# A change to a kernel

A Trainium2 kernel in Tile. Each change is traced through the code before it is run; then its result is given, and at the end why.

## The inputs

From the reference program:

~~~python
D_MODEL = 1024
BATCH = 1
SEQ = 256
DEPTH = 2
MIX_WIDTH = D_MODEL
ATTN_WIDTH = MIX_WIDTH // 2
HGRN_WIDTH = MIX_WIDTH - ATTN_WIDTH
HEAD_DIM = 64
N_ATTN_HEADS = ATTN_WIDTH // HEAD_DIM
HGRN_EXPAND = 64
N_HGRN_HEADS = HGRN_WIDTH // HGRN_EXPAND
HGRN_VDIM = HGRN_WIDTH // N_HGRN_HEADS
DILATED_PATTERNS = ((128, 1), (512, 4), (2048, 16))
ATTN_BLOCK = 128
HGRN_CHUNK = 64
ROPE_THETA = 10000.0
N_EXPERTS = 16
N_GROUPS = 4
EXPERTS_PER_GROUP = N_EXPERTS // N_GROUPS
TOP_K = 2
D_FF_EXPERT = 512
RMS_EPS = 1e-6
IN_COLS = 3 * ATTN_WIDTH + 4 * HGRN_WIDTH
kernel_name = 'hybrid_dilated_attn_hgrn2_grouped_moe_adaln'
_drawn_inputs = setup_inputs
def setup_inputs(seed: int = 0) -> dict:
    key = jax.random.key(seed)
    ks = jax.random.split(key, 16)
    D, E, F = D_MODEL, N_EXPERTS, D_FF_EXPERT
    offsets = jax.random.randint(ks[2], (BATCH, 1), 0, 1024, dtype=jnp.int32)
    positions = (offsets + jnp.arange(SEQ, dtype=jnp.int32)[None, :]).astype(jnp.int32)
    return {
        'x': jax.random.normal(ks[0], (BATCH, SEQ, D), jnp.float32),
        'c': jax.random.normal(ks[1], (BATCH, D), jnp.float32),
        'positions': positions,
        'w_in': jax.random.normal(ks[3], (DEPTH, D, IN_COLS), jnp.float32) * D ** -0.5,
        'w_out': jax.random.normal(ks[4], (DEPTH, MIX_WIDTH, D), jnp.float32) * MIX_WIDTH ** -0.5,
        'attn_norm': 1.0 + 0.05 * jax.random.normal(ks[5], (DEPTH, ATTN_WIDTH), jnp.float32),
        'hgrn_norm': 1.0 + 0.05 * jax.random.normal(ks[6], (DEPTH, HGRN_WIDTH), jnp.float32),
        'lb_params': 0.5 * jax.random.normal(ks[7], (DEPTH, HGRN_WIDTH), jnp.float32),
        'ada_w': jax.random.normal(ks[8], (DEPTH, D, 6 * D), jnp.float32) * (0.5 * D ** -0.5),
        'ada_b': 0.02 * jax.random.normal(ks[9], (DEPTH, 6 * D), jnp.float32),
        'w_router': jax.random.normal(ks[10], (D, E), jnp.float32) * D ** -0.5,
        'b_router': 0.01 * jax.random.normal(ks[11], (E,), jnp.float32),
        'w_gate': jax.random.normal(ks[12], (DEPTH, E, D, F), jnp.float32) * D ** -0.5,
        'w_up': jax.random.normal(ks[13], (DEPTH, E, D, F), jnp.float32) * D ** -0.5,
        'w_down': jax.random.normal(ks[14], (DEPTH, E, F, D), jnp.float32) * F ** -0.5,
        'final_norm': 1.0 + 0.05 * jax.random.normal(ks[15], (D,), jnp.float32),
    }
def setup_inputs(seed=0):
    import zlib
    import numpy as np
    out = dict(_drawn_inputs(seed))
    spreads = {}
    factors = {'hgrn_norm': 2.862, 'lb_params': 4.71}
    for name, (base, spread) in spreads.items():
        noise = np.random.default_rng([zlib.crc32(name.encode()), seed]).standard_normal(out[name].shape)
        drawn = base * np.exp(spread * noise) if base else spread * noise
        out[name] = __import__('jax').numpy.asarray(drawn.astype(out[name].dtype))
    for name, factor in factors.items():
        out[name] = (out[name] * factor).astype(out[name].dtype)
    return out
~~~

## The kernel

This version passes the check below. Parts that the changes do not touch are left out, as marked.

~~~python
from contextlib import ExitStack
import concourse.bass as bass
import concourse.tile as tile
from concourse import mybir
from concourse._compat import with_exitstack
F32 = mybir.dt.float32
I32 = mybir.dt.int32
F32R = mybir.dt.float32r
AF = mybir.ActivationFunctionType
ALU = mybir.AluOpType
AX = mybir.AxisListType
P = 128
D = 1024
S = 256
L = 2
NE = 16
FF = 512
EPS = 1e-6
BIG = 1000.0
SHARES = ((96, 32), (96, 32), (96, 32), (64, 64), (64, 64), (64, 64), (64, 64))
MIX_SLOTS = 8
MOE_EXTRA = 7
HOLD_FROM = 7
SPLIT_BUFS = 4
TWO_PI = 6.283185307179586
C_ID = 0
C_ONE = 128
C_INVF = 256
C_EARLY = 288
C_BIAS = 288
C_U = 672
C_IOTA = 800
C_LM = 1056
C_LO = 1504
C_UP = 1520
C_KEY = 1536
C_NUM = 1552
C_CAP = 1568
C_POW = 1584
C_N = 1600
class Ring:
    def __init__(self, tc, pool, nslots):
        self.nc = tc.nc
        self.free = []
        self.extra = set()
        self.bound = 0
        self.gate = 0
        self.hold = False
        self.specs = []
        self.issued = []
        self.n_issued = 0
        self.count = 0
        self.add(pool, nslots)
    def add(self, pool, n, extra=False):
        for _ in range(n):
            key = (pool, f"w{self.count}")
            self.count += 1
            self.free.append(key)
            if extra:
                self.extra.add(key)
    def pump(self):
        while self.n_issued < len(self.specs) and not self.hold:
            keys = [k for k in self.free if self.n_issued < self.bound or k not in self.extra]
            if not keys or self.n_issued >= self.gate:
                break
            key = keys[0]
            self.free.remove(key)
            pool, tag = key
            label, width, src = self.specs[self.n_issued]
            t = pool.tile([P, 2048], F32, tag=tag, name=f"{tag}_{self.n_issued}")
            v = t.rearrange("p (a b) -> p a b", b=width)
            self.nc.sync.dma_start(v, src() if callable(src) else src)
            self.issued.append((key, label, v))
            self.n_issued += 1
    def drop_extra(self):
        assert all(k in self.free for k in self.extra)
        self.free = [k for k in self.free if k not in self.extra]
        self.extra = set()
    def take(self, label):
        for i, (key, lab, v) in enumerate(self.issued):
            if lab == label:
                del self.issued[i]
                return key, v
        raise KeyError(label)
    def release(self, key):
        self.free.append(key)
        self.pump()
HF, HQ, AQ, AK, AV, HI, HG = 4, 3, 0, 1, 2, 5, 6
@with_exitstack
def tile_trunk(ctx: ExitStack, tc: tile.TileContext, x, c, positions, w_in, w_out, attn_norm,
# ... lines 91 to 93 left out
    pe, ve, ac, gp = nc.tensor, nc.vector, nc.scalar, nc.gpsimd
    cp = ctx.enter_context(tc.tile_pool(name="cp", bufs=1))
    mp = ctx.enter_context(tc.tile_pool(name="mp", bufs=1))
    wp = ctx.enter_context(tc.tile_pool(name="wp", bufs=1))
    pp = ctx.enter_context(tc.tile_pool(name="pp", bufs=2, space=bass.MemoryType.PSUM))
    ps_n = [0]
    def psum(tag):
        ps_n[0] += 1
        return pp.tile([P, 512], F32, tag=tag, name=f"{tag}_{ps_n[0]}")
    ring = Ring(tc, wp, MIX_SLOTS)
    lp = ctx.enter_context(tc.tile_pool(name="lp", bufs=1))
    def spec8(label, src):
        v = src.rearrange("(p j) f -> p j f", j=8)
        return [(label + (h,), 512, v[:, 4 * h:4 * h + 4, :]) for h in range(2)]
    def spec4(label, src, perm):
        v = src.rearrange(perm, p=P)
        return [(label + (h,), 1024, v[:, 2 * h:2 * h + 2, :]) for h in range(2)]
    def add_ada(l, b):
        ring.specs += spec8(("ada", l, b), ada_w[l, :, b * 512:(b + 1) * 512])
    ORDER = (HF, HQ, AQ, AK, AV, HI, HG)
    ADA_AFTER = {HF: ((1, 4),), HQ: (), AQ: ((1, 5),), AK: ((1, 6),), AV: ((1, 7),), HI: ((1, 8),), HG: ((1, 9),)}
    COL_AFTER = {HF: (), HQ: (), AQ: (0,), AK: (1,), AV: (2,), HI: (3,), HG: ()}
    expert = {}
    def expert_spec(nm, w, l, g, i, h):
        def src():
            if g == 0:
                v = w[l, i]
            else:
                v = w[l, bass.ds(expert[l](g, i), 1)].rearrange("o a b -> (o a) b")
            if nm == "d":
                return v.rearrange("(p j) d -> p j d", j=4)[:, 2 * h:2 * h + 2, :]
            return v.rearrange("(p j) f -> p j f", j=8)[:, 4 * h:4 * h + 4, :]
        return ((nm, l, g, i, h), 1024 if nm == "d" else 512, src)
# ... lines 127 to 150 left out
    cs = cp.tile([P, C_N], F32, name="cs")
    X = cp.tile([P, 2, D], F32, name="X")
    cT = cp.tile([P, 8], F32, name="cT")
    brow = cp.tile([P, 512], F32, name="brow")
    posi = cp.tile([P, 2], I32, name="posi")
    wr = cp.tile([P, 8, NE], F32, name="wr")
    br = cp.tile([P, NE], F32, name="br")
    prow = cp.tile([32, P], F32, name="prow")
    pcol = cp.tile([P, 24], F32, name="pcol")
# ... lines 160 to 174 left out
    ring.pump()
    sy.dma_start(cs[:, C_EARLY:C_N], cst[:, C_EARLY:C_N])
    sy.dma_start(wr, w_router.rearrange("(p j) e -> p j e", j=8))
    with nc.allow_non_contiguous_dma(reason="small parameter columns"):
        sy.dma_start(br, b_router[None, :].to_broadcast([P, NE]))
    ring.gate = gates[0]
    lbp = pcol[:, 0:8].rearrange("p (l g) -> p l g", l=L)
    gains = pcol[:, 8:24].rearrange("p (k l g) -> p k l g", k=2, l=L)
    ident = cs[:, C_ID:C_ID + 128]
    abias = cs[:, C_BIAS:C_BIAS + 384]
    umat = cs[:, C_U:C_U + 128]
    ones = cs[:, C_ONE:C_ONE + 128]
    iota = cs[:, C_IOTA:C_IOTA + 256]
    invf = cs[:, C_INVF:C_INVF + 32]
    lm = cs[:, C_LM:C_LM + 448].bitcast(I32).rearrange("p (l t) -> p l t", l=7)
    lo4 = cs[:, C_LO:C_LO + 16].rearrange("p (i j) -> p i j", j=4)
    up4 = cs[:, C_UP:C_UP + 16].rearrange("p (i j) -> p i j", j=4)
    keyc = cs[:, C_KEY:C_KEY + 16]
    num = cs[:, C_NUM:C_NUM + 16]
    caps = cs[:, C_CAP:C_CAP + 16]
    pow2 = cs[:, C_POW:C_POW + 16]
    mhalf = cp.tile([P, 4], F32, name="mhalf")
    gp.memset(mhalf, -0.5)
    cact = cp.tile([P, 8], F32, name="cact")
    cz = cp.tile([P, 8, 32], F32, name="cz")
    gp.memset(cz, 0.0)
    ac.activation(cact, cT, AF.Sigmoid)
    ve.tensor_tensor(cact, cact, cT, op=ALU.mult)
    ve.tensor_copy(cz[:, :, 0], cact)
    lb = cp.tile([P, L, 4], F32, name="lb")
    oml = cp.tile([P, L, 4], F32, name="oml")
    def lower_bounds():
        pst = psum("mm")
        pe.transpose(pst[:, 0:24], prow[0:24, :], ident[0:24, 0:24])
        ve.tensor_copy(pcol, pst[:, 0:24])
        tmp4 = cp.tile([P, 4], F32, name="tmp4")
        mx4 = cp.tile([P, 4], F32, name="mx4")
# ... lines 212 to 223 left out
    cosf = cp.tile([P, 2, 64], F32, name="cosf")
    sinf = cp.tile([P, 2, 64], F32, name="sinf")
    def rope_tables():
        posf = cp.tile([P, 2], F32, name="posf")
        ang = cp.tile([P, 2, 32], F32, name="ang")
        kk = cp.tile([P, 2, 32], F32, name="kk")
        ve.tensor_copy(posf, posi)
        for tt in range(2):
            ve.tensor_scalar(ang[:, tt, :], invf, posf[:, tt:tt + 1], None, op0=ALU.mult)
        magic = 12582912.0
        ve.tensor_scalar(kk, ang, 1.0 / TWO_PI, magic, op0=ALU.mult, op1=ALU.add)
        ve.tensor_scalar(kk, kk, magic, None, op0=ALU.subtract)
        for cc in (6.28125, 0.0019350051879882812, 3.019916050561733e-07):
            ve.scalar_tensor_tensor(ang, kk, -cc, ang, op0=ALU.mult, op1=ALU.add)
# ... lines 238 to 240 left out
        ac.activation(kk, ang, AF.Sin, scale=0.5)
        ve.tensor_tensor(kk, kk, kk, op=ALU.mult)
        ve.tensor_scalar(cosf[:, :, 0:32], kk, -2.0, 1.0, op0=ALU.mult, op1=ALU.add)
        ve.tensor_copy(cosf[:, :, 32:64], cosf[:, :, 0:32])
        ve.tensor_scalar(sinf[:, :, 0:32], sinf[:, :, 32:64], -1.0, None, op0=ALU.mult)
    mcol = cp.tile([P, 2, 8], F32, name="mcol")
    modB = {}
    ssum = cp.tile([P, 4], F32, name="ssum")
    rstd = cp.tile([P, 4], F32, name="rstd")
    def rsqrt_of(dst, src, n):
        gp.tensor_scalar(dst, src, 1.0 / n, EPS, op0=ALU.mult, op1=ALU.add)
        gp.tensor_tensor(dst, dst, mhalf[:, :dst.shape[1]], op=ALU.pow)
    def ada_rows(l, b, tag):
        ps = psum(tag)
        for r in range(2):
            key, w = ring.take(("ada", l, b, r))
            for t in range(4):
                pe.matmul(ps[32 * t:32 * t + 32, :], cz[:, r * 4 + t, :], w[:, t, :], start=(r == 0), stop=(r == 1),
                          tile_position=(0, 32 * t))
            ring.release(key)
        acc = mp.tile([P, 512], F32, tag="acc", name=f"acc{l}_{b}")
        k = l * 12 + b
        ve.scalar_tensor_tensor(acc, brow, ident[:, k:k + 1], ps, op0=ALU.mult, op1=ALU.add)
        return acc
    def ada_init(l, b, tag, eng):
        acc = mp.tile([P, 512], F32, tag=tag, name=f"{tag}{l}_{b}")
        k = l * 12 + b
        eng.tensor_scalar(acc, brow, ident[:, k:k + 1], None, op0=ALU.mult)
        return acc
    def ada_rows_ve(l, b):
        acc = ada_init(l, b, "accn", ve)
        for r in range(2):
            key, w = ring.take(("ada", l, b, r))
            for t in range(4):
                j = r * 4 + t
                ve.scalar_tensor_tensor(acc, w[:, t, :], cact[:, j:j + 1], acc, op0=ALU.mult, op1=ALU.add)
                if t == 3:
                    ring.release(key)
                yield
        ada_col(b, acc, "at")
        yield
    def ada_rows_ap(l, b, out):
        acc = ada_init(l, b, "acc", gp)
        for r in range(2):
            key, w = ring.take(("ada", l, b, r))
            for t in range(4):
                j = r * 4 + t
                ac.activation(w[:, t, :], w[:, t, :], AF.Copy, scale=cact[:, j:j + 1])
                gp.tensor_tensor(acc, acc, w[:, t, :], op=ALU.add)
                if t == 3:
                    ring.release(key)
                yield
        out.append(acc)
    def ada_col(b, acc, tag):
        pst = psum(tag)
        w, half = b // 2, b % 2
        av = acc.rearrange("k (m e) -> k m e", e=8)
        hs = slice(64 * half, 64 * half + 64)
        for j in range(8):
            pe.matmul(pst[hs, j:j + 1], av[:, :, j], ones[:, 0:1], start=True, stop=True,
                      tile_position=(0, 64 * half))
        ve.tensor_scalar(mcol[hs, w, :], pst[hs, 0:8], float(w), None, op0=ALU.add)
    def ada_cols(l):
        prev = None
        for b in range(4):
            acc = ada_rows(l, b, "at")
            if prev is not None:
                ada_col(*prev, "mm")
            prev = (b, acc)
        ada_col(*prev, "mm")
    def ada_block(l, b, pool, on_pe):
        w, half = b // 2 - 2, b % 2
        if half == 0:
            modB[w] = pool.tile([P, D], F32, tag=f"mod{w % 3}", name=f"mod{w}_{l}")
        if on_pe:
            acc = ada_rows(l, b, "at")
            yield
        else:
            box = []
            yield from ada_rows_ap(l, b, box)
            acc = box[0]
        ps = psum("at")
        pe.matmul(ps, ones, acc, start=True, stop=True)
        dst = modB[w][:, half * 512:(half + 1) * 512]
        if w == 2:
            ve.tensor_scalar(dst, ps, 1.0, None, op0=ALU.add)
        else:
            ac.activation(dst, ps, AF.Copy)
        yield
    def rms_stat(junk, tt):
        ac.activation(junk, X[:, tt, :], AF.Square, accum_out=ssum[:, tt:tt + 1])
        rsqrt_of(rstd[:, tt:tt + 1], ssum[:, tt:tt + 1], D)
    def rms_hat(dst, tt):
        rms_stat(dst[:, tt, :], tt)
        ac.activation(dst[:, tt, :], X[:, tt, :], AF.Copy, scale=rstd[:, tt:tt + 1])
    halves = ((0, 64, 0), (64, 128, 1))
    def mixing(l, sp, carry):
        xh = mp.tile([P, 2, D], F32, tag="h", name=f"xh{l}")
        pss = [psum(t) for t in ("tr", "tr", "hg", "hg")]
        for tt in range(2):
            rms_hat(xh, tt)
            for j in range(8):
                o = (j % 2) * 256 + tt * 128
                pe.transpose(pss[j // 2][:, o:o + 128], xh[:, tt, j::8], ident)
        if l == 0:
            rope_tables()
            lower_bounds()
            ada_cols(0)
        F = sp.tile([P, 4, S], F32, tag="F", name="F")
        K = sp.tile([P, 4, S], F32, tag="K", name="K")
        Q = sp.tile([P, 4, 2, S], F32, tag="Q", name="Q")
        VG = mp.tile([P, 2048], F32, tag="h", name=f"VG{l}")
        Vh = VG[:, 0:1024].rearrange("p (t e) -> p t e", t=2)
        G = VG[:, 1024:2048].rearrange("p (g t) -> p g t", g=4)
        V = sp.tile([P, 2, 512], F32, tag="V", name="V")
        QT = sp.tile([P, 4, 2, S], F32, tag="QT", name="QT")
        KT = sp.tile([P, 4, S], F32, tag="KT", name="KT")
        ST0 = sp.tile([P, 8, S], F32, tag="ST0", name="ST0")
        ST1 = sp.tile([P, 8, P], F32, tag="ST1", name="ST1")
# ... lines 360 to 364 left out
        pieces = [(("in", l, b, h), j, 0, j == 3) for b in ORDER for h in range(2) for j in range(4)]
        pieces += [(("out", l, 0, h), j, c0, j == 1 and c0 == 512) for h in range(2) for j in range(2) for c0 in (0, 512)]
        pieces += [(("out", l, 1, h), j, c0, j == 1 and c0 == 512) for c0 in (0, 512) for h in range(2) for j in range(2)]
        held = {}
        n_split = [0]
        def split_next():
# ... lines 371 to 377 left out
            key, wt = held[lab]
            src = wt[:, j, c0:c0 + 512]
            hi = lp.tile([P, 512], F32R, tag="whi", bufs=SPLIT_BUFS, name="whi")
            lo = lp.tile([P, 512], F32R, tag="wlo", bufs=SPLIT_BUFS, name="wlo")
            ac.activation(hi, src, AF.Copy)
            (gp if i % 3 == 2 else ve).tensor_tensor(lo, src, hi.bitcast(F32), op=ALU.subtract)
            splits.append((hi, lo))
            if last:
                ring.release(key)
        def next_split(ahead=True):
            if not splits:
                split_next()
            r = splits.pop(0)
            if ahead:
                split_next()
            return r
        for _ in range(SPLIT_BUFS - 1):
            split_next()
        hH = lp.tile([P, 8, S], F32R, tag="hH", name="hH")
        hL = lp.tile([P, 8, S], F32R, tag="hL", name="hL")
        for j in range(8):
            ps = pss[j // 2][:, (j % 2) * 256:(j % 2) * 256 + 256]
            if j % 2 == 0:
                t32 = lp.tile([P, 2, S], F32, tag="rt1", bufs=2, name="t32")
# ... lines 402 to 406 left out
        def mm3(ps, aH, aL, bH, bL, first, last):
            pe.matmul(ps, aH, bH, start=first, stop=False)
            pe.matmul(ps, aH, bL, start=False, stop=False)
            pe.matmul(ps, aL, bH, start=False, stop=last)
        def chan_major():
            pss = [psum("mm"), psum("mm")]
            for j in range(8):
                hi, lo = next_split()
                for cg in range(4):
                    cc = slice(cg * 128, (cg + 1) * 128)
                    o = pss[cg // 2][:, (cg % 2) * 256:(cg % 2) * 256 + 256]
                    mm3(o, hi[:, cc], lo[:, cc], hH[:, j, :], hL[:, j, :], j == 0 and cg % 2 == 0, j == 7 and cg % 2 == 1)
                if j < 7:
                    yield None
            yield [ps.rearrange("p (i t) -> p i t", i=2) for ps in pss]
        def tok_major():
            pss = [psum("mm"), psum("mm")]
            for j in range(8):
                hi, lo = next_split()
                for tt in range(2):
                    tk = slice(tt * 128, (tt + 1) * 128)
                    mm3(pss[tt], hH[:, j, tk], hL[:, j, tk], hi, lo, j == 0, j == 7)
                if j < 7:
                    yield None
            yield pss
        def rotary_store(pss, which):
            raws = []
            for tt in range(2):
                t1 = lp.tile([P, 8, 64], F32, tag="rt1", bufs=2, name="rt1")
                ac.activation(t1, pss[tt].rearrange("p (h e) -> p h e", e=64), AF.Copy)
                raws.append(t1)
            for tt in range(2):
                t1 = raws[tt]
                t2 = sp.tile([P, 8, 64], F32, tag="rt2", bufs=2, name="rt2")
# ... lines 441 to 493 left out
        def rotaries():
            for which in range(2):
                while len(state.get("rot", ())) <= which:
                    yield
                for _ in state["rot"][which]:
                    yield
            state["qk"] = True
        def hgrn_scores():
# ... lines 502 to 517 left out
            for lv in range(7):
                h = 1 << lv
                nb = 64 // h
                ntot = sp.tile([P, 4, S // (2 * h)], F32, tag=f"tot{lv}", name=f"tot{lv}") if lv < 6 else None
# ... lines 522 to 554 left out
        AT = sp.tile([P, 4, S], F32, tag="AT", name="AT")
        rng = ((0, 128), (128, 384))
        def attention():
# ... lines 558 to 561 left out
            def finish(hh, sc, po):
# ... lines 563 to 566 left out
                et = sp.tile([P, 384], F32, tag="et", bufs=2, name="et")
# ... lines 568 to 576 left out
            for hh in range(9):
                if hh < 8:
# ... lines 579 to 582 left out
                    sc = sp.tile([P, 384], F32, tag="sc", bufs=2, name="sc")
                    mx = sp.tile([P, 2], F32, tag="mx", bufs=2, name="mx")
                    dn = sp.tile([P, 2], F32, tag="dn", bufs=2, name="dn")
# ... lines 586 to 620 left out
        def ada_rest():
            for i, b in enumerate(ORDER):
                for pe_, a in ADA_AFTER[b]:
                    while n_split[0] < 8 * i + 8:
                        yield
                    yield from ada_block(l, a, mp, pe_)
        def ada_next():
            for i, b in enumerate(ORDER):
                for a in COL_AFTER[b]:
                    while n_split[0] < 8 * i + 8:
                        yield
                    yield from ada_rows_ve(l + 1, a)
        def run(gens):
            gens = list(gens)
            while gens:
                gens = [g for g in gens if next(g, gens) is not gens]
# ... lines 637 to 645 left out
        after = sp.tile([P, 1], F32, tag="mx", bufs=2, name="after")
        ve.tensor_scalar(after, state["dn"][:, 0:1], 0.0, 1.0, op0=ALU.mult, op1=ALU.add)
        ac.activation(G, G, AF.Sigmoid, scale=after)
        MH = lp.tile([P, 8, S], F32R, tag="hH", name="MH")
        ML = lp.tile([P, 8, S], F32R, tag="hL", name="ML")
        M32 = sp.tile([P, 4, S], F32, tag="Q", name="M32")
# ... lines 652 to 655 left out
        sqA = sp.tile([P, 4, S], F32, tag="F", name="sqA")
        sqR = sp.tile([P, 4, S], F32, tag="K", name="sqR")
# ... lines 658 to 670 left out
        carry.update(MH=MH, ML=ML, mm3=mm3, next_split=next_split)
    def out_proj(l, MH, ML, mm3, next_split):
        def add_x(ps, tt, hf, k, eng):
            ds_ = slice(hf * 512, (hf + 1) * 512)
            u = lp.tile([P, 512], F32, tag="rt1", bufs=2, name="u")
            ve.scalar_tensor_tensor(u, ps, rstd[:, k:k + 1], modB[0][:, ds_], op0=ALU.mult, op1=ALU.mult)
            eng.tensor_tensor(X[:, tt, ds_], X[:, tt, ds_], u, op=ALU.add)
        pss = [psum(t) for t in ("mm", "mm", "at", "at")]
        for cg in range(4):
            for hf in range(2):
                hi, lo = next_split()
                for tt in range(2):
                    tk = slice(tt * 128, (tt + 1) * 128)
                    mm3(pss[tt * 2 + hf], MH[:, cg, tk], ML[:, cg, tk], hi, lo, cg == 0, cg == 3)
        for tt in range(2):
            for hf in range(2):
                add_x(pss[tt * 2 + hf], tt, hf, tt, gp)
        for hf in range(2):
            ws = [next_split(False) for cg in range(4)]
            pss = [psum("mm") for tt in range(2)]
            for tt in range(2):
                tk = slice(tt * 128, (tt + 1) * 128)
                for cg, (hi, lo) in enumerate(ws):
                    mm3(pss[tt], MH[:, 4 + cg, tk], ML[:, 4 + cg, tk], hi, lo, cg == 0, cg == 3)
                if hf == 1:
                    yield "mm", tt
                add_x(pss[tt], tt, hf, 2 + tt, ve)
                if hf == 1:
                    yield "x", tt
    def router_logits(h2T, tt, lt):
        tk = slice(tt * 128, (tt + 1) * 128)
        ps = psum("at")
        for j in range(8):
            pe.matmul(ps[0:16, 0:128], wr[:, j, :], h2T[:, j, tk], start=(j == 0), stop=(j == 7))
        ac.activation(lt[:, tk], ps[0:16, 0:128], AF.Copy)
    def router(lt, sp):
        pt = psum("tr")
        for tt in range(2):
            pe.transpose(pt[:, tt * 16:(tt + 1) * 16], lt[:, tt * 128:(tt + 1) * 128], ident[0:16, 0:16])
        def t(shape, name):
            return sp.tile([P] + shape, F32, tag=name, name=name)
        e = t([8, 4], "e")
        ef = e.rearrange("p (t g) i -> p t (g i)", t=2)
        m2 = t([2, 1], "m2")
        ve.tensor_tensor(ef, pt[:, 0:32].rearrange("p (t e) -> p t e", t=2),
                         br[:, None, :].to_broadcast([P, 2, 16]), op=ALU.add)
        ve.tensor_reduce(m2[:, :, 0], ef, axis=AX.X, op=ALU.max)
        ve.tensor_tensor(ef, ef, m2.to_broadcast([P, 2, 16]), op=ALU.subtract)
        ac.activation(e, e, AF.Exp)
        ve.tensor_reduce(m2[:, :, 0], ef, axis=AX.X, op=ALU.add)
        ve.reciprocal(m2, m2)
        ve.tensor_tensor(ef, ef, m2.to_broadcast([P, 2, 16]), op=ALU.mult)
        def ranks(v, n, nm):
            a4, b4 = t([n, 4, 4], nm + "a"), t([n, 4, 4], nm + "b")
            r = t([n, 4], nm + "r")
            vj = v[:, :, None, :].to_broadcast([P, n, 4, 4])
            vi = v[:, :, :, None].to_broadcast([P, n, 4, 4])
            ve.tensor_tensor(a4, vj, vi, op=ALU.is_ge)
            ve.tensor_tensor(b4, vj, vi, op=ALU.is_gt)
            ve.tensor_tensor(a4, a4, lo4[:, None].to_broadcast([P, n, 4, 4]), op=ALU.mult)
            ve.tensor_tensor(b4, b4, up4[:, None].to_broadcast([P, n, 4, 4]), op=ALU.mult)
            ve.tensor_tensor(a4, a4, b4, op=ALU.add)
            ve.tensor_reduce(r, a4, axis=AX.X, op=ALU.add)
            return r
        sel = t([8, 4], "sel")
        cw = t([8, 4], "cw")
        r4 = ranks(e, 8, "q")
        ve.tensor_scalar(sel, r4, 1.5, None, op0=ALU.is_lt)
        ve.tensor_tensor(cw, e, sel, op=ALU.mult)
        gs = t([8], "gs")
        ve.tensor_reduce(gs, cw, axis=AX.X, op=ALU.add)
        rg = ranks(gs.rearrange("p (t g) -> p t g", t=2), 2, "g").rearrange("p t g -> p (t g)")
        gsel = t([8, 1], "gsel")
        ve.tensor_scalar(gsel[:, :, 0], rg, 0.5, None, op0=ALU.is_lt)
        ve.tensor_tensor(sel, sel, gsel.to_broadcast([P, 8, 4]), op=ALU.mult)
        rk = t([2, 16], "rk")
        sf = sel.rearrange("p (t g) i -> p t (g i)", t=2)
        pk = psum("at")
        pe.matmul(pk[:, 0:16], umat, sf[:, 0, :], start=True, stop=True)
        pe.matmul(pk[:, 16:32], ones, sf[:, 0, :], start=True, stop=False)
        pe.matmul(pk[:, 16:32], umat, sf[:, 1, :], start=False, stop=True)
        pe.matmul(pk[:, 32:48], ones, sf[:, 0, :], start=True, stop=False)
        pe.matmul(pk[:, 32:48], ones, sf[:, 1, :], start=False, stop=True)
        gr = t([8, 1], "gr")
        ve.reciprocal(gr[:, :, 0], gs)
        ve.tensor_tensor(gr, gr, gsel, op=ALU.mult)
        ve.tensor_tensor(cw, cw, gr.to_broadcast([P, 8, 4]), op=ALU.mult)
        ve.scalar_tensor_tensor(rk, sf, -BIG, pk[:, 0:32].rearrange("p (t e) -> p t e", t=2), op0=ALU.mult,
                                op1=ALU.add)
        cwf = cw.rearrange("p (t g) i -> p t (g i)", t=2)
        def order():
            n = 14
            cnt = t([16], "cnt")
            key = t([16], "key")
            ve.tensor_copy(cnt, pk[:, 32:48])
            ve.scalar_tensor_tensor(key, cnt, 16.0, keyc, op0=ALU.mult, op1=ALU.add)
            cmp_ = t([n, n], "cmp")
            ke = key[:, 2:16]
            ve.tensor_tensor(cmp_, ke[:, None, :].to_broadcast([P, n, n]), ke[:, :, None].to_broadcast([P, n, n]),
                             op=ALU.is_gt)
            r = t([n, 1], "r")
            ve.tensor_reduce(r[:, :, 0], cmp_, axis=AX.X, op=ALU.add)
            oh = t([n, n], "oh")
            ve.tensor_tensor(oh, r.rearrange("p e o -> p o e").to_broadcast([P, n, n]),
                             num[:, 0:n, None].to_broadcast([P, n, n]), op=ALU.is_equal)
            ve.tensor_tensor(cmp_, oh, num[:, None, 2:16].to_broadcast([P, n, n]), op=ALU.mult)
            idf = t([n], "idf")
            ve.tensor_reduce(idf, cmp_, axis=AX.X, op=ALU.add)
            idi = sp.tile([P, n], I32, tag="idi", name="idi")
            ve.tensor_copy(idi, idf)
            rp = t([2, n], "rp")
            wp_ = t([2, n], "wp_")
            for dst, src in ((rp, rk), (wp_, cwf)):
                for tt in range(2):
                    ve.tensor_tensor(cmp_, oh, src[:, tt:tt + 1, 2:16].to_broadcast([P, n, n]), op=ALU.mult)
                    ve.tensor_reduce(dst[:, tt, :], cmp_, axis=AX.X, op=ALU.add)
            return cnt, oh, idi, rp, wp_
        def excess(cnt, oh):
# ... lines 789 to 792 left out
            codei = sp.tile([P, 2], I32, tag="codei", name="codei")
            cmp_ = t([n, n], "cmp")
            ve.tensor_copy(cap, caps)
            ve.tensor_tensor(cmp_, oh, caps[:, 2:16, None].to_broadcast([P, n, n]), op=ALU.mult)
            ve.tensor_reduce(cap[:, 2:16], cmp_.rearrange("p k e -> p e k"), axis=AX.X, op=ALU.add)
            ve.tensor_tensor(bits[:, 0, :], cnt, cap, op=ALU.is_gt)
            ve.scalar_tensor_tensor(bits[:, 1, :], cap, 128.0, cnt, op0=ALU.add, op1=ALU.is_lt)
            ve.tensor_tensor(bits, bits, pow2[:, None, :].to_broadcast([P, 2, 16]), op=ALU.mult)
            ve.tensor_reduce(codef, bits, axis=AX.X, op=ALU.add)
            ve.tensor_copy(codei, codef)
            return cap, codei
        return rk, cwf, order, excess
    def norm2(l, h2T, lt, steps):
        h2 = mp.tile([P, 2, D], F32, tag="h", name=f"h2{l}")
        def head(tt):
            rms_stat(h2[:, tt, :], tt)
            ve.scalar_tensor_tensor(h2[:, tt, :], X[:, tt, :], rstd[:, tt:tt + 1], modB[2], op0=ALU.mult,
                                    op1=ALU.mult)
            ve.tensor_tensor(h2[:, tt, :], h2[:, tt, :], modB[1], op=ALU.add)
        def turn(tt):
            for jq in range(2):
                ps = psum("tr")
                for i in range(4):
                    pe.transpose(ps[:, i * 128:(i + 1) * 128], h2[:, tt, 4 * jq + i::8], ident)
                dst = h2T[:, 4 * jq:4 * jq + 4, tt * 128:(tt + 1) * 128]
                (ac.copy if jq or tt == 0 else ve.tensor_copy)(dst, ps.rearrange("p (i t) -> p i t", i=4))
            router_logits(h2T, tt, lt)
        for what, tt in steps:
            if what == "x":
                head(tt)
                if tt == 1:
                    turn(1)
            elif tt == 1:
                turn(0)
        return h2
    def moe(l, sp, h2, lt):
        hH = lp.tile([P, 2, D], F32R, tag="hH", name="h2H")
        hL = lp.tile([P, 2, D], F32R, tag="hL", name="h2L")
        rk, cw, order, excess = router(lt, sp)
        def one_hot(dst, cols, parts, base=0):
            for tt in range(2):
                for (a, b), col in zip(parts, cols):
                    ve.tensor_scalar(dst[:, tt, a:b], iota[:, base:base + b - a], col[:, tt:tt + 1], None,
                                     op0=ALU.is_equal)
        def wide(n, cols, name):
            return [lp.tile([P, 512 // cols, cols], F32, tag="whi", bufs=SPLIT_BUFS, name=name) for _ in range(n)]
        def work(shape, dt, name):
            return lp.tile([P] + shape, dt, tag="wlo", bufs=SPLIT_BUFS, name=name)
        def gather_one(Pm):
            hg = wide(2, P, "hg")
            for jb in range(2):
                ps = psum("tr")
                for jj in range(4):
                    for tt in range(2):
                        pe.matmul(ps[:, jj * 128:(jj + 1) * 128], h2[:, tt, jb * 4 + jj::8], Pm[:, tt, :].bitcast(F32),
                                  start=(tt == 0), stop=(tt == 1))
                (ac.copy if jb else ve.tensor_copy)(hg[jb], ps.rearrange("p (j s) -> p j s", j=4))
            return [hg[j // 4][:, j % 4, :] for j in range(8)]
        def gather_two(Pm):
# ... lines 852 to 863 left out
        def slots(Pm, wcols, parts):
            Pf = Pm.bitcast(F32)
            sc = lp.tile([P, S], F32R, tag="rt1", bufs=2, name="scat")
            cws = sp.tile([P, 1], F32, tag="cws", bufs=2, name="cws")
# ... lines 868 to 877 left out
        def tiles(parts):
            r = []
            for i, (a, b) in enumerate(parts):
                while a < b:
                    n = next(n for n in (128, 64, 32) if a % n == 0 and a + n <= b)
                    r.append((i, a, n))
                    a += n
            return r
        def mm_tiles(ps, lhs, ws, ts_, first, last):
            for i, a, n in ts_:
                pe.matmul(ps[a:a + n, :], lhs[:, a:a + n], ws[i], start=first, stop=last,
                          tile_position=(0, a) if n < 128 else None)
        def proj(ps, hg, w, ts_):
            for j in range(8):
                mm_tiles(ps, hg[j], [w[j // 4][i][:, j % 4, :] for i in range(len(w[0]))], ts_, j == 0, j == 7)
        def gate(hg, wg, ts_):
            pg = psum("mm")
            proj(pg, hg, wg, ts_)
            a = work([FF], F32, "a")
            ac.activation(a, pg, AF.Silu)
            return a
        def up(hg, wu, a, ts_, fill=None):
            pu = psum("mm")
            proj(pu, hg, wu, ts_)
            ve.tensor_tensor(a, a, pu, op=ALU.mult)
            if fill:
                fill()
            pt = psum("tr")
            for jj in range(4):
                pe.transpose(pt[:, jj * 128:(jj + 1) * 128], a[:, jj::4], ident)
            aT = work([4, P], F32, "aT")
            ac.activation(aT, pt.rearrange("p (j s) -> p j s", j=4), AF.Copy)
            return aT
        def down(aT, wd, ts_):
            pss = [psum("hg"), psum("hg")]
            for jj in range(4):
                for hf in range(2):
                    ws = [w[:, jj % 2, hf * 512:(hf + 1) * 512] for w in wd[jj // 2]]
                    mm_tiles(pss[hf], aT[:, jj, :], ws, ts_, jj == 0, jj == 3)
            return pss
        def weigh(yy, ps, cws, hf):
            u = mp.tile([P, 512], F32, tag="accn", name="u")
            ve.scalar_tensor_tensor(u, ps, cws, modB[3][:, hf * 512:(hf + 1) * 512], op0=ALU.mult, op1=ALU.mult)
            ac.activation(yy[:, 0, :], u, AF.Copy)
            ve.tensor_tensor(yy[:, 1, :], u, yy[:, 0, :].bitcast(F32), op=ALU.subtract)
        def scatter(yy, sc, hf, tt):
            ds_ = slice(hf * 512, (hf + 1) * 512)
            ps = psum("at")
            for i in range(2):
                pe.matmul(ps, sc[:, tt * 128:(tt + 1) * 128], yy[:, i, :], start=(i == 0), stop=(i == 1))
            ve.tensor_tensor(X[:, tt, ds_], X[:, tt, ds_], ps, op=ALU.add)
        def take4(nm, g):
            r = [[ring.take((nm, l, g, i, h)) for i in range(2)] for h in range(2)]
            return [k for row in r for k, _ in row], [[v for _, v in row] for row in r]
        even = ((0, 64), (64, 128))
        cols = {0: ([rk[:, :, e] for e in range(2)], [cw[:, :, e] for e in range(2)], even)}
        Pm0 = work([2, P], F32R, "Pm0")
        one_hot(Pm0, cols[0][0], even)
        hgs = {0: gather_one(Pm0)}
        cnt, oh, idi, rp, wp_ = order()
        expert[l] = lambda g, i: nc.sync.value_load(idi[0:1, (13 - (g - 1) if i else g - 1):][:, 0:1], min_val=2, max_val=15)
        ring.gate = gates[l + 1] if l + 1 < L else len(ring.specs)
        ring.pump()
        for q in range(7):
            n = SHARES[q][0]
            cols[q + 1] = ([rp[:, :, k] for k in (q, 13 - q)], [wp_[:, :, k] for k in (q, 13 - q)],
                           ((0, n), (n, 128)))
        for tt in range(2):
            ac.activation(hH[:, tt, :], h2[:, tt, :], AF.Copy)
            gp.tensor_tensor(hL[:, tt, :], h2[:, tt, :], hH[:, tt, :].bitcast(F32), op=ALU.subtract)
        for b in (10, 11):
            for _ in ada_block(l, b, mp, True):
                pass
        sl = {0: slots(Pm0, cols[0][1], even)}
        cap, codei = excess(cnt, oh)
        prev = None
        for g in range(8):
# ... lines 955 to 979 left out
            yy = mp.tile([P, 2, 2, 512], F32R, tag="h", name="yy")
# ... lines 981 to 985 left out
            def fin(yy, sc):
                for tt in range(2):
                    for hf in range(2):
                        scatter(yy[:, hf], sc, hf, tt)
# ... lines 990 to 993 left out
        with tc.If(code[0] > 0):
            ve.tensor_tensor(rk, rk, cap[:, None, :].to_broadcast([P, 2, 16]), op=ALU.subtract)
            for e in range(NE):
                with tc.If(((code[0] >> e) & 1) > 0):
                    ws = {}
                    for nm, w in (("g", w_gate), ("u", w_up), ("d", w_down)):
# ... lines 1000 to 1003 left out
                        for h in range(2):
                            t_ = sp.tile([P, 2048], F32, tag=ring_tags[len(ws) * 2 - 2 + h], name="wx")
# ... lines 1006 to 1008 left out
                    def more(p):
# ... lines 1010 to 1024 left out
                        for hf, ps in enumerate(down(aT_, ws["d"], ts_)):
                            yy_ = mp.tile([P, 2, 512], F32R, tag="h", name="yyx")
                            weigh(yy_, ps, cws_, hf)
                            for tt in range(2):
                                scatter(yy_, sc_, hf, tt)
                    more(0)
                    with tc.If(((code[1] >> e) & 1) > 0):
                        more(1)
    for l in range(L):
        carry = {}
        with tc.tile_pool(name=f"mix{l}", bufs=1) as sp:
            mixing(l, sp, carry)
        with tc.tile_pool(name=f"moe{l}", bufs=1) as sp:
            ring.bound = bounds[l]
            ring_tags = [f"w{ring.count + i}" for i in range(MOE_EXTRA)]
            ring.add(sp, MOE_EXTRA - 1, True)
            ring.pump()
            lt = mp.tile([16, S], F32, tag="lt", name=f"lt{l}")
            h2T = sp.tile([P, 8, S], F32, tag=ring_tags[-1], name="h2T")
            h2 = norm2(l, h2T, lt, out_proj(l, **carry))
            ring.add(sp, 1, True)
            ring.pump()
            moe(l, sp, h2, lt)
            ring.drop_extra()
            ring.hold = False
            ring.pump()
    xo = mp.tile([P, 2, D], F32, tag="h", name="xo")
    fn = mp.tile([P, D], F32, tag="mod0", name="fn")
    ac.dma_start(fn, final_norm[None, :].to_broadcast([P, D]))
    ov = out[0].rearrange("(t p) d -> p t d", p=P)
    for tt in range(2):
# ... lines 1056 to 1058 left out
def _caps():
    caps = [64] * 16
    for q in range(7):
        caps[2 + q], caps[15 - q] = SHARES[q]
    return caps
def _constants():
    import numpy as np
    cst = np.zeros((P, C_N), np.float32)
    cst[:, C_ID:C_ID + 128] = np.eye(128)
    p = np.arange(128)[:, None]
    def bias(q, k):
        d = q - k
        n = ((d >= 0) & (d <= 128)).astype(int) + ((d >= 0) & (d % 4 == 0)) + ((d >= 0) & (d % 16 == 0))
        return np.where(n > 0, 8.0 * np.log(np.maximum(n, 1)), -1e30)
    cst[:, C_BIAS:C_BIAS + 128] = bias(p, np.arange(128)[None, :])
    cst[:, C_BIAS + 128:C_BIAS + 384] = bias(p + 128, np.arange(256)[None, :])
    cst[:, C_U:C_U + 128] = (p < np.arange(128)[None, :])
    cst[:, C_ONE:C_ONE + 128] = 1.0
    cst[:, C_IOTA:C_IOTA + 256] = np.arange(256)[None, :] - BIG
    cst[:, C_INVF:C_INVF + 32] = (10000.0 ** (-np.arange(32) / 32.0))[None, :]
    lm = np.zeros((P, 7, 64), np.float32)
    s = np.arange(128)
    for lv in range(7):
        h = 1 << lv
        for b in range(64 // h):
            lm[:, lv, b * h:(b + 1) * h] = ((s // h) == 2 * b)[:, None]
    cst[:, C_LM:C_LM + 448] = lm.reshape(P, 448)
    i, j = np.arange(4)[:, None], np.arange(4)[None, :]
    cst[:, C_LO:C_LO + 16] = (j < i).reshape(-1)
    cst[:, C_UP:C_UP + 16] = (j > i).reshape(-1)
    cst[:, C_KEY:C_KEY + 16] = 15 - np.arange(16)
    cst[:, C_NUM:C_NUM + 16] = np.arange(16)
    cst[:, C_CAP:C_CAP + 16] = _caps()
    cst[:, C_POW:C_POW + 16] = 2.0 ** np.arange(16)
    return cst
_INS = ['x', 'c', 'positions', 'w_in', 'w_out', 'attn_norm', 'hgrn_norm', 'lb_params', 'ada_w', 'ada_b',
        'w_router', 'b_router', 'w_gate', 'w_up', 'w_down', 'final_norm']
_OUTS = [((1, 256, 1024), 'float32')]
def kernel(**inputs):
# ... lines 1098 to 1101 left out
    from concourse.bass_utils import run_bass_kernel_spmd as _run
    nc = _bacc.Bacc("TRN2", target_bir_lowering=False, num_devices=1)
    arrays, args = {}, []
    cst = _constants()
    named = [(n, _np.ascontiguousarray(inputs[n])) for n in _INS] + [("cst", cst)]
    for name, a in named:
        arrays[f"in_{name}_dram"] = a
        args.append(nc.dram_tensor(f"in_{name}_dram", a.shape, _mybir.dt.from_np(a.dtype), kind="ExternalInput").ap())
    for i, (shape, dtype) in enumerate(_OUTS):
        dt = _mybir.dt.from_np(_np.dtype(dtype))
        args.append(nc.dram_tensor(f"out_{i}_dram", shape, dt, kind="ExternalOutput").ap())
# ... lines 1113 to 1118 left out
~~~

## The check

Each version is built for the chip and then run in the instruction-level simulator with its race detector on. The run must end, and the outputs must be finite and agree with the reference within bounds. A version can fail by a data race, a semaphore race, a deadlock, NaN or inf, wrong values, a read of memory that it has not written, or a refusal by the build. The simulator fills memory that was never written with NaN and refuses most reads of bytes that still belong to an earlier tile. Tile gives a tile its slot at its first write; tiles of one tag take their slots in the order in which the code first writes them, while other ready work may be reordered; a deadlock over slots is found when the kernel is built. The race detector takes semaphore waits and drains, with what follows from them, as order. Queue order serves between TensorE's matmuls and transposes, except in the row-tile case below; on another engine it does not order a compute instruction's write after an earlier compute instruction's read, whatever the distance. It also counts as data races, when nothing orders them, two engines on one PSUM bank and 32-partition quadrant, reads included; two matmuls from different row tiles of one tiling mode into one bank and quadrant; and two Pool instructions in which different Q7 cores both read or both write the same 16 partitions, the cores being counted from each operand's start partition. A wait on an engine's compute instruction covers its earlier compute instructions. Most reads of SBUF or PSUM bytes last written under another tensor's name are refused, padding included.

## Change 1, to the kernel above

~~~diff
--- before.py
+++ after.py
@@ -32,7 +32,7 @@
 C_IOTA = 800
 C_LM = 1056
 C_LO = 1504
-C_UP = 1520
+C_LIM = 1520
 C_KEY = 1536
 C_NUM = 1552
 C_CAP = 1568
@@ -188,7 +188,8 @@
     invf = cs[:, C_INVF:C_INVF + 32]
     lm = cs[:, C_LM:C_LM + 448].bitcast(I32).rearrange("p (l t) -> p l t", l=7)
     lo4 = cs[:, C_LO:C_LO + 16].rearrange("p (i j) -> p i j", j=4)
-    up4 = cs[:, C_UP:C_UP + 16].rearrange("p (i j) -> p i j", j=4)
+    lim2 = cs[:, C_LIM:C_LIM + 4]
+    lim1 = cs[:, C_LIM + 4:C_LIM + 8]
     keyc = cs[:, C_KEY:C_KEY + 16]
     num = cs[:, C_NUM:C_NUM + 16]
     caps = cs[:, C_CAP:C_CAP + 16]
@@ -243,7 +244,7 @@
         ve.tensor_scalar(cosf[:, :, 0:32], kk, -2.0, 1.0, op0=ALU.mult, op1=ALU.add)
         ve.tensor_copy(cosf[:, :, 32:64], cosf[:, :, 0:32])
         ve.tensor_scalar(sinf[:, :, 0:32], sinf[:, :, 32:64], -1.0, None, op0=ALU.mult)
-    mcol = cp.tile([P, 2, 8], F32, name="mcol")
+    mcol = cp.tile([P, 4, 8], F32, name="mcol")
     modB = {}
     ssum = cp.tile([P, 4], F32, name="ssum")
     rstd = cp.tile([P, 4], F32, name="rstd")
@@ -293,13 +294,13 @@
         out.append(acc)
     def ada_col(b, acc, tag):
         pst = psum(tag)
-        w, half = b // 2, b % 2
+        w, half = {0: 0, 1: 1, 3: 2, 4: 3}[b // 2], b % 2
         av = acc.rearrange("k (m e) -> k m e", e=8)
         hs = slice(64 * half, 64 * half + 64)
         for j in range(8):
             pe.matmul(pst[hs, j:j + 1], av[:, :, j], ones[:, 0:1], start=True, stop=True,
                       tile_position=(0, 64 * half))
-        ve.tensor_scalar(mcol[hs, w, :], pst[hs, 0:8], float(w), None, op0=ALU.add)
+        ve.tensor_scalar(mcol[hs, w, :], pst[hs, 0:8], float(w % 2), None, op0=ALU.add)
     def ada_cols(l):
         prev = None
         for b in range(4):
@@ -326,6 +327,8 @@
             ve.tensor_scalar(dst, ps, 1.0, None, op0=ALU.add)
         else:
             ac.activation(dst, ps, AF.Copy)
+        if w in (1, 2):
+            ada_col(b, acc, "at")
         yield
     def rms_stat(junk, tt):
         ac.activation(junk, X[:, tt, :], AF.Square, accum_out=ssum[:, tt:tt + 1])
@@ -380,7 +383,7 @@
             hi = lp.tile([P, 512], F32R, tag="whi", bufs=SPLIT_BUFS, name="whi")
             lo = lp.tile([P, 512], F32R, tag="wlo", bufs=SPLIT_BUFS, name="wlo")
             ac.activation(hi, src, AF.Copy)
-            (gp if i % 3 == 2 else ve).tensor_tensor(lo, src, hi.bitcast(F32), op=ALU.subtract)
+            (gp if i % 3 == 2 and i < 56 else ve).tensor_tensor(lo, src, hi.bitcast(F32), op=ALU.subtract)
             splits.append((hi, lo))
             if last:
                 ring.release(key)
@@ -692,66 +695,78 @@
                 tk = slice(tt * 128, (tt + 1) * 128)
                 for cg, (hi, lo) in enumerate(ws):
                     mm3(pss[tt], MH[:, 4 + cg, tk], ML[:, 4 + cg, tk], hi, lo, cg == 0, cg == 3)
-                if hf == 1:
-                    yield "mm", tt
                 add_x(pss[tt], tt, hf, 2 + tt, ve)
-                if hf == 1:
-                    yield "x", tt
-    def router_logits(h2T, tt, lt):
-        tk = slice(tt * 128, (tt + 1) * 128)
-        ps = psum("at")
-        for j in range(8):
-            pe.matmul(ps[0:16, 0:128], wr[:, j, :], h2T[:, j, tk], start=(j == 0), stop=(j == 7))
-        ac.activation(lt[:, tk], ps[0:16, 0:128], AF.Copy)
-    def router(lt, sp):
-        pt = psum("tr")
+    def router_weights(sp):
+        wrs = sp.tile([P, 8, NE], F32, tag="wrs", name="wrs")
+        wrt = sp.tile([P, 8, NE], F32, tag="wrt", name="wrt")
+        lcon = sp.tile([P, NE], F32, tag="lcon", name="lcon")
+        ve.tensor_tensor(wrs, wr, mcol[:, 3, :, None].to_broadcast([P, 8, NE]), op=ALU.mult)
+        ve.tensor_tensor(wrt, wr, mcol[:, 2, :, None].to_broadcast([P, 8, NE]), op=ALU.mult)
+        ve.tensor_reduce(lcon, wrt.rearrange("p j e -> p e j"), axis=AX.X, op=ALU.add)
+        ps = psum("tr")
+        pe.matmul(ps[:, 0:NE], ones, lcon, start=True, stop=True)
+        ve.tensor_tensor(lcon, ps[:, 0:NE], br, op=ALU.add)
+        return wrs, lcon
+    def norm2(l, xT, wrs):
+        h2 = mp.tile([P, 2, D], F32, tag="h", name=f"h2{l}")
+        lg = psum("at")
         for tt in range(2):
-            pe.transpose(pt[:, tt * 16:(tt + 1) * 16], lt[:, tt * 128:(tt + 1) * 128], ident[0:16, 0:16])
+            tk = slice(tt * 128, (tt + 1) * 128)
+            for jq in range(2):
+                ps = psum("tr")
+                for i in range(4):
+                    pe.transpose(ps[:, i * 128:(i + 1) * 128], X[:, tt, 4 * jq + i::8], ident)
+                (ac.copy if jq else ve.tensor_copy)(xT[:, 4 * jq:4 * jq + 4, tk], ps.rearrange("p (i t) -> p i t", i=4))
+            for j in range(8):
+                pe.matmul(lg[:, tt * NE:(tt + 1) * NE], xT[:, j, tk], wrs[:, j, :], start=(j == 0), stop=(j == 7))
+            rms_stat(h2[:, tt, :], tt)
+        for tt in range(2):
+            ve.scalar_tensor_tensor(h2[:, tt, :], X[:, tt, :], rstd[:, tt:tt + 1], modB[2], op0=ALU.mult,
+                                    op1=ALU.mult)
+            ve.tensor_tensor(h2[:, tt, :], h2[:, tt, :], modB[1], op=ALU.add)
+        return h2, lg
+    def router(lg, lcon, sp):
         def t(shape, name):
             return sp.tile([P] + shape, F32, tag=name, name=name)
         e = t([8, 4], "e")
         ef = e.rearrange("p (t g) i -> p t (g i)", t=2)
         m2 = t([2, 1], "m2")
-        ve.tensor_tensor(ef, pt[:, 0:32].rearrange("p (t e) -> p t e", t=2),
-                         br[:, None, :].to_broadcast([P, 2, 16]), op=ALU.add)
+        for tt in range(2):
+            ve.scalar_tensor_tensor(ef[:, tt, :], lg[:, tt * NE:(tt + 1) * NE], rstd[:, tt:tt + 1], lcon, op0=ALU.mult,
+                                    op1=ALU.add)
         ve.tensor_reduce(m2[:, :, 0], ef, axis=AX.X, op=ALU.max)
         ve.tensor_tensor(ef, ef, m2.to_broadcast([P, 2, 16]), op=ALU.subtract)
         ac.activation(e, e, AF.Exp)
         ve.tensor_reduce(m2[:, :, 0], ef, axis=AX.X, op=ALU.add)
         ve.reciprocal(m2, m2)
         ve.tensor_tensor(ef, ef, m2.to_broadcast([P, 2, 16]), op=ALU.mult)
-        def ranks(v, n, nm):
+        def ahead(v, n, nm, limit):
             a4, b4 = t([n, 4, 4], nm + "a"), t([n, 4, 4], nm + "b")
             r = t([n, 4], nm + "r")
             vj = v[:, :, None, :].to_broadcast([P, n, 4, 4])
             vi = v[:, :, :, None].to_broadcast([P, n, 4, 4])
             ve.tensor_tensor(a4, vj, vi, op=ALU.is_ge)
-            ve.tensor_tensor(b4, vj, vi, op=ALU.is_gt)
             ve.tensor_tensor(a4, a4, lo4[:, None].to_broadcast([P, n, 4, 4]), op=ALU.mult)
-            ve.tensor_tensor(b4, b4, up4[:, None].to_broadcast([P, n, 4, 4]), op=ALU.mult)
-            ve.tensor_tensor(a4, a4, b4, op=ALU.add)
-            ve.tensor_reduce(r, a4, axis=AX.X, op=ALU.add)
+            ve.tensor_tensor(b4, a4, a4.rearrange("p n i j -> p n j i"), op=ALU.subtract)
+            ve.tensor_reduce(r, b4, axis=AX.X, op=ALU.add)
+            ve.tensor_tensor(r, r, limit[:, None, :].to_broadcast([P, n, 4]), op=ALU.is_lt)
             return r
-        sel = t([8, 4], "sel")
         cw = t([8, 4], "cw")
-        r4 = ranks(e, 8, "q")
-        ve.tensor_scalar(sel, r4, 1.5, None, op0=ALU.is_lt)
+        sel = ahead(e, 8, "q", lim2)
         ve.tensor_tensor(cw, e, sel, op=ALU.mult)
         gs = t([8], "gs")
         ve.tensor_reduce(gs, cw, axis=AX.X, op=ALU.add)
-        rg = ranks(gs.rearrange("p (t g) -> p t g", t=2), 2, "g").rearrange("p t g -> p (t g)")
-        gsel = t([8, 1], "gsel")
-        ve.tensor_scalar(gsel[:, :, 0], rg, 0.5, None, op0=ALU.is_lt)
+        gsel = ahead(gs.rearrange("p (t g) -> p t g", t=2), 2, "g", lim1).rearrange("p t g -> p (t g)")[:, :, None]
         ve.tensor_tensor(sel, sel, gsel.to_broadcast([P, 8, 4]), op=ALU.mult)
         rk = t([2, 16], "rk")
         sf = sel.rearrange("p (t g) i -> p t (g i)", t=2)
+        sa = sel.rearrange("p g i -> p (g i)")
         pk = psum("at")
-        pe.matmul(pk[:, 0:16], umat, sf[:, 0, :], start=True, stop=True)
-        pe.matmul(pk[:, 16:32], ones, sf[:, 0, :], start=True, stop=False)
-        pe.matmul(pk[:, 16:32], umat, sf[:, 1, :], start=False, stop=True)
+        pe.matmul(pk[:, 0:32], umat, sa, start=True, stop=False)
+        pe.matmul(pk[:, 16:32], ones, sf[:, 0, :], start=False, stop=True)
         pe.matmul(pk[:, 32:48], ones, sf[:, 0, :], start=True, stop=False)
         pe.matmul(pk[:, 32:48], ones, sf[:, 1, :], start=False, stop=True)
-        gr = t([8, 1], "gr")
+        gr = t([8, 1], "gi")
         ve.reciprocal(gr[:, :, 0], gs)
         ve.tensor_tensor(gr, gr, gsel, op=ALU.mult)
         ve.tensor_tensor(cw, cw, gr.to_broadcast([P, 8, 4]), op=ALU.mult)
@@ -802,33 +817,10 @@
             ve.tensor_copy(codei, codef)
             return cap, codei
         return rk, cwf, order, excess
-    def norm2(l, h2T, lt, steps):
-        h2 = mp.tile([P, 2, D], F32, tag="h", name=f"h2{l}")
-        def head(tt):
-            rms_stat(h2[:, tt, :], tt)
-            ve.scalar_tensor_tensor(h2[:, tt, :], X[:, tt, :], rstd[:, tt:tt + 1], modB[2], op0=ALU.mult,
-                                    op1=ALU.mult)
-            ve.tensor_tensor(h2[:, tt, :], h2[:, tt, :], modB[1], op=ALU.add)
-        def turn(tt):
-            for jq in range(2):
-                ps = psum("tr")
-                for i in range(4):
-                    pe.transpose(ps[:, i * 128:(i + 1) * 128], h2[:, tt, 4 * jq + i::8], ident)
-                dst = h2T[:, 4 * jq:4 * jq + 4, tt * 128:(tt + 1) * 128]
-                (ac.copy if jq or tt == 0 else ve.tensor_copy)(dst, ps.rearrange("p (i t) -> p i t", i=4))
-            router_logits(h2T, tt, lt)
-        for what, tt in steps:
-            if what == "x":
-                head(tt)
-                if tt == 1:
-                    turn(1)
-            elif tt == 1:
-                turn(0)
-        return h2
-    def moe(l, sp, h2, lt):
+    def moe(l, sp, h2, lg, lcon):
         hH = lp.tile([P, 2, D], F32R, tag="hH", name="h2H")
         hL = lp.tile([P, 2, D], F32R, tag="hL", name="h2L")
-        rk, cw, order, excess = router(lt, sp)
+        rk, cw, order, excess = router(lg, lcon, sp)
         def one_hot(dst, cols, parts, base=0):
             for tt in range(2):
                 for (a, b), col in zip(parts, cols):
@@ -932,7 +924,8 @@
         even = ((0, 64), (64, 128))
         cols = {0: ([rk[:, :, e] for e in range(2)], [cw[:, :, e] for e in range(2)], even)}
         Pm0 = work([2, P], F32R, "Pm0")
-        one_hot(Pm0, cols[0][0], even)
+        ve.tensor_tensor(Pm0.rearrange("p t (e s) -> p t e s", e=2), iota[:, None, None, 0:64].to_broadcast([P, 2, 2, 64]),
+                         rk[:, :, 0:2, None].to_broadcast([P, 2, 2, 64]), op=ALU.is_equal)
         hgs = {0: gather_one(Pm0)}
         cnt, oh, idi, rp, wp_ = order()
         expert[l] = lambda g, i: nc.sync.value_load(idi[0:1, (13 - (g - 1) if i else g - 1):][:, 0:1], min_val=2, max_val=15)
@@ -1039,12 +1032,13 @@
             ring_tags = [f"w{ring.count + i}" for i in range(MOE_EXTRA)]
             ring.add(sp, MOE_EXTRA - 1, True)
             ring.pump()
-            lt = mp.tile([16, S], F32, tag="lt", name=f"lt{l}")
-            h2T = sp.tile([P, 8, S], F32, tag=ring_tags[-1], name="h2T")
-            h2 = norm2(l, h2T, lt, out_proj(l, **carry))
+            xT = sp.tile([P, 8, S], F32, tag=ring_tags[-1], name="xT")
+            wrs, lcon = router_weights(sp)
+            out_proj(l, **carry)
+            h2, lg = norm2(l, xT, wrs)
             ring.add(sp, 1, True)
             ring.pump()
-            moe(l, sp, h2, lt)
+            moe(l, sp, h2, lg, lcon)
             ring.drop_extra()
             ring.hold = False
             ring.pump()
@@ -1085,7 +1079,8 @@
     cst[:, C_LM:C_LM + 448] = lm.reshape(P, 448)
     i, j = np.arange(4)[:, None], np.arange(4)[None, :]
     cst[:, C_LO:C_LO + 16] = (j < i).reshape(-1)
-    cst[:, C_UP:C_UP + 16] = (j > i).reshape(-1)
+    cst[:, C_LIM:C_LIM + 4] = np.arange(4) - 1.5
+    cst[:, C_LIM + 4:C_LIM + 8] = np.arange(4) - 2.5
     cst[:, C_KEY:C_KEY + 16] = 15 - np.arange(16)
     cst[:, C_NUM:C_NUM + 16] = np.arange(16)
     cst[:, C_CAP:C_CAP + 16] = _caps()
~~~

### Trace

**Step 1, the hunks in order.**
- `C_UP` becomes `C_LIM`, with `lim2` at columns 1520:1524 and `lim1` at 1524:1528. `up4` goes.
- `mcol` grows to [P,4,8]. `ada_col` gets an index map and `float(w % 2)`.
- `ada_block` also calls `ada_col(b, acc, "at")` for w in (1,2), which takes one more PSUM tile of "at".
- `split_next` sends splits from i=56 on to Vector only.
- `out_proj` loses its yields. `router_weights` is new: `wrs`, `wrt`, `lcon` and one "tr" bank.
- `norm2` is rewritten: raw X is transposed into `xT`, with logits in one "at" bank `lg`.
- `router` uses `lg`, `lcon` and `rstd`. `ranks` becomes `ahead`, pk columns 0:32 are regrouped, and `gr` moves to tag "gi".
- `Pm0` comes from one `tensor_tensor`. The main loop is reordered and the constants are changed.

**Step 2, limits and ranking.** Does `ahead` give the old choice? a4[i,j] = [v_j>=v_i]·[j<i], and b4 = a4 − a4 transposed. For j<i this is [v_j>=v_i]. For j>i it is −[v_i>=v_j] = [v_j>v_i]−1. The sum is therefore rank_i − (3−i). Rank < 1.5 means sum < i−1.5, and the constant is `np.arange(4) - 1.5`. Rank < 0.5 means sum < i−2.5, and the constant is `np.arange(4) - 2.5`. By hand, i=0 at rank 1 has sum −2 < −1.5, selected; at rank 2 it has −1, not selected; i=3 at rank 1 has 1 < 1.5, selected. Ties follow the same rule as before. `b4` is a separate tile, so the transposed read does not overlap its output. Each operand has three free dims, as [n,4,4] had before.

**Step 3, tags in `router`.** Does `gsel` survive? `ahead(..., "g", lim1)` returns r under tag "gr", which is [2,4]. Had `gr` stayed at tag "gr", a one-slot pool would have had two live tiles. The line is `gr = t([8, 1], "gi")`, so `gsel` lives until its last reader. `sel` is tag "qr", used once. Later names are "cnt", "key", "cmp", "r", "oh", "idf", "idi", "rp" and "wp_", with no overlap. The hidden lines of `excess` are partly unseen; its printed lines use none of these tags. The `gsel` shape is [P,2,4] to [P,8] to [P,8,1], as its two readers need.

**Step 4, `ada_col` from `ada_block`.** b=6,7 give b//2=3, slot 2, adding 0 (w=1, the shift). b=8,9 give b//2=4, slot 3, adding 1 (w=2, the scale). b=0..3 keep slots 0 and 1 with 0 and 1 added. b=4,5 have w=0 and b=10,11 have w=3; `if w in (1, 2)` excludes both, so key 2 or 5 of the map is never looked up. Halves 0 and 1 fill partitions 0:64 and 64:128. Partition 64·half+m, index j, holds channel 512·half+8m+j = 8p+j, which matches `wr` loaded as "(p j) e".

**Step 5, PSUM tag "at" in mixing.** Can the third tile lock up? In order: the rows tile is read into `acc`, `ps` is read into `dst`, `pst` is read into `mcol`. Each reader precedes the next call and depends on no later tile. At most one slot is needed at a time beyond whatever attention holds, and `ada_rows` followed by `ps` already asks for that. `acc` has one slot, and its new readers stand before the next block's write. Attention's own PSUM lines are left out. Each matmul with start=True writes its own column and accumulates nothing, so the zero-region clear does no harm (the Trainium skill's PSUM page). No lock is visible.

**Step 6, `out_proj`.** With both yields removed, is it still a generator that would never run? The printed body holds no other yield, so `out_proj(l, **carry)` executes at the call. It returns None and nobody uses the value. X is complete before `norm2` reads it, with Tile placing the waits.

**Step 7, `router_weights`.** Writers: `mcol[:, 2:4]` comes from blocks 6..9 of this layer, whose `modB` results `norm2` needs as well; `wr` and `br` come from DMA. `wrs` = wr·(1+scale). `lcon` is the sum over j of wr·shift, summed over partitions by `ones` and then added to `br`. Final logits: rstd·X·wr(1+scale) + shift·wr + b, equal to the old h2·wr + b. `lcon` is rewritten after the matmul that reads it, a tracked dependency. One PSUM input per Vector instruction. Bytes: +512+512+64+64+32 = 1184 against −1024 (`lt`) −128 (`sel`) −32 (`gsel`) = 1184, level during MoE and lower during mixing.

**Step 8, `norm2`.** For tt=0, jq=0, transposes of X[:,0,0::8]..3::8 fill a "tr" bank and are copied to xT[:,0:4,0:128]; jq=1 fills 4:8. Then eight matmuls give lg[:,0:16]. For tt=1 they give lg[:,16:32]; its start clears only bits, after the tt=0 sums are complete. The output is [tokens,16], so `rstd[:, tt]` is the right per-partition scalar. `rms_stat` rewrites rstd 0 and 1 after `add_x` has read them, tracked. Its junk in h2 is overwritten in full. `xT` has tag `ring_tags[-1]`; `ring.add(sp, 1, True)` hands out that tag only after all `xT` accesses are written.

**Step 9, `pk`.** `umat`·`sa` fills 0:32 with start=True. `ones`·sf[0] adds on 16:32, whose bits are set. The next start on 32:48 clears bits, but 0:32 is finished and its data stays. Columns 0:16 never get stop. The skill's PSUM page says last_mm has no observable effect, and `chan_major` likewise puts stop only on the second half of a bank. Values: tile 0 prefix, then tile 1 prefix plus tile 0 total, as before. The "at" pair is `lg` then `pk`; the next "at" tile comes in `ada_block` 10, after `lg` has been read.

**Step 10, `Pm0` and splits.** iota 0:64 is broadcast over t and e, and rk[:,:,0:2] over s. Position 64e+s is compared with rank s−1000, the same as the two parts at base 0. An F32R output from `tensor_tensor` is what `lo` already is. Both inputs start at partition 0, so no quadrant mismatch. Moving late splits to Vector changes the engine only; i's definition is left out.

**Step 11, weighing.** Rounding of the logits changes at fp32 level, so a near tie in the top two could flip a token; that is the main residual risk, with unseen PSUM use in attention behind it. The riskiest new access is the read of `mcol[:, 2:4]` in `router_weights`, closed by `if w in (1, 2): ada_col(b, acc, "at")` with the map {3: 2, 4: 3}. No fault was found, so a pass is expected.

Verdict before the run: it passes the check (chance of passing: 88 in 100).

### Result

The version passed the check.

## Why change 1 passed

A near version deadlocked:

~~~text
DeadlockException: Deadlock detected!
Tile gr_2131 (needed by I-2132, InstReciprocal from kernel.py::769) is waiting for a slot of tag 'gr' (without tag= or offset=, a tile's tag is its name) of pool 'moe0' (bufs=1); all of that tag's slots are held by gr_2119.
Tile cmp_2269 (needed by I-2271, InstTensorTensor from kernel.py::810) is waiting for a slot of tag 'cmp' (without tag= or offset=, a tile's tag is its name) of pool 'moe0' (bufs=1); all of that tag's slots are held by cmp_2164.
Tile hg_139_2750 (needed by I-2752, InstMatmult from kernel.py::879) is waiting for a slot of tag 'hg' of pool 'pp' (bufs=2); all of that tag's slots are held by hg_125_2450, hg_126_2451.
[cut]
~~~

From that version to this one:

~~~diff
--- before.py
+++ after.py
@@ -764,7 +764,8 @@
         pk = psum("at")
         pe.matmul(pk[:, 0:32], umat, sa, start=True, stop=False)
-        pe.matmul(pk[:, 16:48], ones, sa, start=False, stop=False)
-        pe.matmul(pk[:, 32:48], ones, sf[:, 0, :], start=False, stop=True)
-        gr = t([8, 1], "gr")
+        pe.matmul(pk[:, 16:32], ones, sf[:, 0, :], start=False, stop=True)
+        pe.matmul(pk[:, 32:48], ones, sf[:, 0, :], start=True, stop=False)
+        pe.matmul(pk[:, 32:48], ones, sf[:, 1, :], start=False, stop=True)
+        gr = t([8, 1], "gi")
         ve.reciprocal(gr[:, :, 0], gs)
         ve.tensor_tensor(gr, gr, gsel, op=ALU.mult)
~~~

The likeliest break is the lifetime of `gsel`. It used to be its own tile, but now it is a view of the tile that `ahead` returns under `nm + "r"`. With nm "g" that tag is "gr", in a pool opened with `bufs=1`. The weight tile `gr` is first written by `ve.reciprocal(gr[:, :, 0], gs)`, and `gsel` is read one line later in `ve.tensor_tensor(gr, gr, gsel, op=ALU.mult)`. The line `gr = t([8, 1], "gi")` gives the new tile a different slot, so both can live.

The near version had `t([8, 1], "gr")`. Its message says gr_2131, needed by the InstReciprocal, waits for the one slot held by gr_2119. The holder cannot be released before the multiply that reads it, and that multiply needs the reciprocal's output. The waits on 'cmp' and 'hg' are likely consequences. The regrouped `pk` matmuls in the same hunk are not named by the message; by the PSUM page's bit rule both forms give the same counts (not run in isolation).

The kernel before change 1 also used tag "gr" twice. There `ve.tensor_scalar(gsel[:, :, 0], rg, 0.5, ...)` read the ranks into a separate `gsel` tile before the reciprocal. The slot rule comes from the message and the check's text.

On a chip. No chip run of this version is shown, and a pass in the simulator leaves that open.

The trace in hindsight. Step 3 decided it: it names the two live tiles of a one-slot pool and the "gi" line that separates them. One side remark there is false: of `excess`, "its printed lines use none of these tags". They include `cmp_ = t([n, n], "cmp")`, a tag on the step's own list. It is harmless, because the last reads of the earlier "cmp" tile stand in `order()`, which is called before `excess`. Recounted and holding: the limits in step 2, the slots in step 4, 1184 bytes against 1184 in step 7. Steps 3, 5 and 10 leaned on left-out parts of `excess`, attention and `split_next`; the pass settles those doubts for the simulator, including the near-tie worry of step 11 on the tested input only.

To carry over. When a helper's returned tile replaces a copy of it in a one-slot pool, build the tag string the helper forms and check that no tile of that tag is first written before the returned tile's last read where that read needs the new tile's data.
